# A change to a kernel

A Trainium2 kernel in Tile. Each change is traced through the code before it is run; then its result is given, and at the end why.

## The inputs

From the reference program:

~~~python
D_MODEL = 1024
BATCH = 1
SEQ = 512
DEPTH = 1
CHUNK = 64
QBLK = 128
N_MIXERS = 4
N_MEM = 256
ATT_HEADS = 16
ATT_HD = D_MODEL // ATT_HEADS
ML_HEADS = 4
ML_DK = D_MODEL // 2 // ML_HEADS
ML_DV = D_MODEL // ML_HEADS
GLA_HEADS = 4
GLA_DK = D_MODEL // 2 // GLA_HEADS
GLA_DV = D_MODEL // GLA_HEADS
GLA_RANK = 16
GLA_TAU = 16.0
XA_HEADS = 4
XA_HD = D_MODEL // XA_HEADS
D_FF = 2816
CONV_W = 3
DN_ALPHA = (2.0 * DEPTH) ** 0.25
DN_BETA = (8.0 * DEPTH) ** -0.25
LN_EPS = 1e-5
RMS_EPS = 1e-6
FOX_F_BIAS = 2.0
ML_F_BIAS = 3.0
SB_IN = 3 * D_MODEL
FOX_IN = 3 * D_MODEL + ATT_HEADS
ML_WIDTHS = [ML_HEADS * ML_DK, ML_HEADS * ML_DK, ML_HEADS * ML_DV, ML_HEADS * ML_DV, ML_HEADS, ML_HEADS]
GLA_WIDTHS = [GLA_HEADS * GLA_DK, GLA_HEADS * GLA_DK, GLA_HEADS * GLA_DV, GLA_HEADS * GLA_DV, GLA_RANK]
F32 = jnp.float32
DEPTH_2 = 2
N_A = DEPTH_2 // 2
N_B = DEPTH_2 - N_A
EPS = 1e-6
D_FF_2 = ((8 * D_MODEL + 3 * 256 - 1) // (3 * 256)) * 256
SSM_EXPAND = 2
CONV_W_2 = 4
def setup_inputs(seed=0):
    out = dict(first_inputs(seed))
    for name, value in second_inputs(seed + 1).items():
        if name != "x":
            out[name + "_2"] = value
    return out
def setup_inputs(seed=0):
    import zlib
    import numpy as np
    out = dict(_drawn_inputs(seed))
    spreads = {}
    factors = {'ffn_conv_b': 3.667, 'cmp_pos_k_2': 7.18}
    for name, (base, spread) in spreads.items():
        noise = np.random.default_rng([zlib.crc32(name.encode()), seed]).standard_normal(out[name].shape)
        drawn = base * np.exp(spread * noise) if base else spread * noise
        out[name] = __import__('jax').numpy.asarray(drawn.astype(out[name].dtype))
    for name, factor in factors.items():
        out[name] = (out[name] * factor).astype(out[name].dtype)
    return out
~~~

## The kernel

This version passes the check below. Parts that the changes do not touch are left out, as marked.

~~~python
import math
from contextlib import ExitStack
import numpy as np
import concourse.bass as bass
import concourse.tile as tile
from concourse import mybir
from concourse.masks import make_identity
from concourse._compat import with_exitstack
F32 = mybir.dt.float32
FR = mybir.dt.float32r
BF = mybir.dt.bfloat16
AF = mybir.ActivationFunctionType
ALU = mybir.AluOpType
AX = mybir.AxisListType
P = 128
T = 512
D = 1024
NT = 4
NK = 8
# ... lines 20 to 25 left out
NRAW, NWH = 4, 6
# ... lines 27 to 29 left out
COLS = {}
def _col_layout():
    at = 0
    for name, n in (("ln_g", 24), ("ln_b", 24), ("ffn_conv", 132), ("ffn_conv_b", 44),
                    ("npre_mix", 16), ("npre_ffn", 16), ("npost_mix", 16), ("npost_ffn", 16),
                    ("kv_norm", 8), ("mod_b", 96), ("kv_mod_b", 16), ("c", 8),
                    ("ssm_conv", 96), ("ssm_conv_b", 24), ("ssm_norm", 16), ("ssm_d", 16)):
        COLS[name] = (at, n)
        at += n
    return at
NCOLS = _col_layout()
class Stream:
    def __init__(self, nc, pool, plan, raw_bufs, hl_bufs, ahead):
        self.nc, self.pool, self.plan = nc, pool, plan
        self.rb, self.hb, self.ahead = raw_bufs, hl_bufs, ahead
        self.at = 0
        self.n_dma = 0
        self.n_split = 0
        self.raw = {}
        self.hl = {}
# ... lines 50 to 56 stand in the diff
        w = self.plan[i][2]
        t = self.raw.pop(i)
        h = self.pool.tile([P, 1024], FR, name=f"wh{i}", tag="wh", bufs=self.hb)
        l = self.pool.tile([P, 1024], FR, name=f"wl{i}", tag="wl", bufs=self.hb)
        self.nc.scalar.copy(h[:, :w], t[:, :w])
        self.nc.vector.tensor_sub(l[:, :w], t[:, :w], h[:, :w].bitcast(F32))
        self.hl[i] = (h, l)
    def fill(self, upto):
        upto = min(upto, len(self.plan) - 1)
        while self.n_split <= upto:
            while self.n_dma <= self.n_split:
                self._dma(self.n_dma)
                self.n_dma += 1
            self._split(self.n_split)
            self.n_split += 1
    def group(self, names, aheads):
        at = self.at
        return [self.take(n, a, at) for n, a in zip(names, aheads)]
    def take(self, name, ahead=None, oldest=None):
        i = self.at
        assert self.plan[i][0] == name, (self.plan[i][0], name)
        self.fill(i + (self.ahead if ahead is None else ahead))
        self.at += 1
        oldest = i if oldest is None else oldest
        while self.n_dma < min(self.n_split + self.rb, len(self.plan)):
# ... lines 82 to 85 left out
        return self.hl.pop(i)
def run_gens(*gens):
    live = [[g, float(next(g)), 0.0] for g in gens]
    stuck = set()
    while live:
# ... lines 91 to 93 left out
        try:
            c = next(e[0])
# ... lines 96 to 108 left out
def kernel_body(ctx: ExitStack, tc: tile.TileContext, ins, out, dbg=None):
    nc = tc.nc
    dbg = dbg or {}
    mm = nc.tensor.matmul
    V, S, G = nc.vector, nc.scalar, nc.gpsimd
    cp = ctx.enter_context(tc.tile_pool(name="cp", bufs=1))
    wp = ctx.enter_context(tc.tile_pool(name="wp", bufs=1))
    bp = ctx.enter_context(tc.tile_pool(name="bp", bufs=1))
    sp = ctx.enter_context(tc.tile_pool(name="sp", bufs=4))
    pp = ctx.enter_context(tc.tile_pool(name="pp", bufs=8, space=bass.MemoryType.PSUM))
# ... lines 119 to 124 left out
    def gt(shape=(P, 1024), dt=F32, name="g"):
        return bp.tile(list(shape), dt, name=nm(name), tag="g", bufs=NG)
    def st(shape=(P, 512), dt=F32, name="s"):
        return bp.tile(list(shape), dt, name=nm(name), tag="s", bufs=NS)
    def bank(name="b"):
        return pp.tile([P, 512], F32, name=nm(name), tag="b", bufs=8)
    def small(w, name, bufs=3):
        return sp.tile([P, w], F32, name=nm(name), tag=name, bufs=bufs)
    def xt_pair():
        h = bp.tile([P, NK, T], FR, name=nm("xTh"), tag="xTh", bufs=1)
        l = bp.tile([P, NK, T], FR, name=nm("xTl"), tag="xTl", bufs=1)
        return h, l
    def f(ap):
        return ap.bitcast(F32)
# ... lines 139 to 143 left out
    G.memset(sbmask, 0.0)
    G.affine_select(out=sbmask, in_=sbmask, compare_op=ALU.is_gt, fill=NEG, base=0,
                    pattern=[[-1, P]], channel_multiplier=1)
    mhalf = cp.tile([P, 1], F32, name="mhalf")
    G.memset(mhalf, -0.5)
    onesr = cp.tile([P, P], FR, name="onesr")
    onesf = onesr.bitcast(F32)
    one = st((P, P), name="one")
    G.memset(one, 1.0)
# ... lines 153 to 158 left out
    G.memset(cmaskb, 0.0)
    G.affine_select(out=cmaskb, in_=cmaskb, compare_op=ALU.is_ge, fill=NEG, base=0,
# ... lines 161 to 164 left out
        at = COLS[name][0] + i
# ... lines 166 to 177 left out
    def plan_ffn(up, down, tag):
        u, d = add(tag + "u", up), add(tag + "d", down)
        j0 = 0
        for n in FFN_GROUPS:
            for j in range(j0, j0 + n):
                plan.extend([u[j], u[NFF + j]])
            for h in range(2):
                plan.extend(d[h * 11 + j0 // 2: h * 11 + (j0 + n) // 2])
# ... lines 186 to 197 left out
    plan += add("nsao", "w_nsao")
    plan_ffn("w_f3u", "w_f3d", "f3")
    ws = Stream(nc, wp, plan, NRAW, NWH, 2)
    def mm3(o, lh, ll, rh, rl, start, stop):
        mm(o, lh, rl, start=start, stop=False)
        mm(o, lh, rh, start=False, stop=False)
        mm(o, ll, rh, start=False, stop=stop)
    def split(psrc, h, l, scale=None):
        if scale is None:
            S.copy(h, psrc)
            V.tensor_sub(l, psrc, f(h))
        else:
            S.mul(h, psrc, scale)
            V.scalar_tensor_tensor(l, psrc, scale, f(h), ALU.mult, ALU.subtract)
    def ws_unit(b, u, x, c0, c1):
        h, l = u
        for k in range(NK):
            sl = slice(k * P, (k + 1) * P)
            mm3(b[:, c0:c1], h[:, sl], l[:, sl], x[0][:, k, c0:c1], x[1][:, k, c0:c1],
                k == 0, k == NK - 1)
    def staggered(names, unit, evac, rest):
        us = ws.group(names, [0] * len(names))
        bs = [bank() for _ in us]
        rest = list(rest)
        for q in range(len(us) + 1):
            while rest and rest[0][0] <= q:
                rest.pop(0)[1]()
                if not rest:
                    ws.fill(ws.at + 1)
# ... lines 227 to 232 left out
    def ws_stage(name, n, x, evac, stag=0, tail=None):
        yield n * 5.2
        if stag:
            yield from staggered([name] * stag, [lambda u, b, c: ws_unit(b, u, x, *c)] * stag, evac, tail)
        for q in range(stag, n):
            u = ws.take(name)
# ... lines 239 to 242 left out
    def drive(gen):
        for _ in gen:
            pass
    def ts_mm(b, u, kk, kt, t, start, stop):
        h, l = u
        sl = slice(t * P, (t + 1) * P)
        mm3(b, kt[0][:, sl], kt[1][:, sl], h[:, kk * 512:(kk + 1) * 512],
# ... lines 250 to 256 left out
    def down(name, kts, half0, half1, stages=(), last=True):
        n = len(kts) // 2
        yield n * 10.4
        bs = [bank() for _ in range(NT)]
        for u in range(n):
            while kts[2 * u] is None or kts[2 * u + 1] is None:
                yield None
            w = ws.take(name)
            for t in range(NT):
                for kk in range(2):
                    ts_mm(bs[t], w, kk, kts[2 * u + kk], t, u == 0 and kk == 0, u == n - 1 and kk == 1)
# ... lines 268 to 271 left out
        for u in range(n - nl):
            w = ws.take(name)
            for t in range(NT):
                for kk in range(2):
                    ts_mm(bs[t], w, kk, kts[2 * u + kk], t, u == 0 and kk == 0, u == n - 1 and kk == 1)
# ... lines 277 to 280 left out
        if nl:
            wl = ws.group([name] * nl, [0] * (nl - 1) + [NWH - nl])
        for t in range(NT):
            if nl:
                for i, w in enumerate(wl):
                    u = n - nl + i
                    for kk in range(2):
                        ts_mm(bs[t], w, kk, kts[2 * u + kk], t, u == 0 and kk == 0, u == n - 1 and kk == 1)
# ... lines 289 to 294 left out
    def to_xT(src, t, x, ga, gb):
        sl = slice(t * P, (t + 1) * P)
        x32 = gt((P, NK, P), name="x32")
# ... lines 298 to 304 left out
        for q in range(2):
            ks = slice(4 * q, 4 * q + 4)
            S.copy(x[0][:, ks, sl], x32[:, ks, :])
            V.tensor_sub(x[1][:, ks, sl], x32[:, ks, :], f(x[0][:, ks, sl]))
    def rstd(var, eps, name="rs"):
# ... lines 310 to 312 left out
        G.tensor_tensor(r, ve, mhalf, ALU.pow)
        return r
    def rstd_sum(ss):
        ve = small(1, "ve")
        V.tensor_scalar(ve, ss, 1.0 / D, RMS_EPS, ALU.mult, ALU.add)
        r = small(1, "rs")
        G.tensor_tensor(r, ve, mhalf, ALU.pow)
        return r
    h = [None] * NT
    hsp = tc.dram_tile([T, D], F32, name="hsp")
    modc = cp.tile([P, 112], F32, name="modc")
    cs = cp.tile([P, 8], F32, name="cs")
    class Mods:
        def __init__(self):
# ... lines 327 to 329 left out
            self.raw, self.acc, self.pend = [], None, None
            self.limit, self.idle = 0, 0
        def _load(self, upto):
            while self.loaded < min(upto, len(self.order)):
                r = st(name="mraw")
                nc.scalar.dma_start(r, ins["w_mod"][self.order[self.loaded]])
                self.raw.append(r)
# ... lines 337 to 340 left out
        def _step(self):
# ... lines 342 to 352 left out
            r = self.raw.pop(0)
# ... lines 354 to 374 left out
        def _reduce(self, i, acc):
            b = bank()
            for q in range(4):
                mm(b[:, q:q + 1], acc[:, q * P:(q + 1) * P], onesf[:, 0:1], start=True, stop=True)
# ... lines 379 to 381 left out
    def diag_prep(cl, n):
        gh = sp.tile([P, n], FR, name=nm("gh"), tag="gh", bufs=2)
        gl = small(n, "gl", bufs=2)
# ... lines 385 to 387 left out
        for src in (f(gh), gl):
            d = st((P, n, P), FR, name="dg")
# ... lines 390 to 393 left out
    def diag_rows(ds):
        b = bank()
        for q, d in enumerate(ds):
            mm(b, onesr, d.rearrange("p a b -> p (a b)"), start=q == 0, stop=q == 1)
        return b
    def gate_row(gate, npost):
        name, idx = npost
        gc = small(8, "gc", bufs=2)
        V.tensor_mul(gc, modc[:, gate * 8:gate * 8 + 8], col(name, idx * 8, 8))
        gp = gt(name="gp")
        for hf in range(2):
            ds = diag_prep(gc[:, hf * 4:hf * 4 + 4], 4)
            yield gp
            S.copy(gp[:, hf * 512:(hf + 1) * 512], diag_rows(ds))
        yield gp
    rows = {}
    def row(key, i):
        t = gt(name="row")
# ... lines 412 to 416 left out
    def ln_half(t, b, hf):
        sl = slice(hf * 512, (hf + 1) * 512)
        V.scalar_tensor_tensor(h[t][:, sl], h[t][:, sl], ALPHA, b, ALU.mult, ALU.add)
        if hf == 0:
            stats[t] = small(12, "bst", bufs=5)
        V.bn_stats(stats[t][:, hf * 6:(hf + 1) * 6], h[t][:, sl])
    def ln_stat(t):
        mv = small(2, "mv")
        V.bn_aggr(mv, stats.pop(t))
        stats[t] = mv, rstd(mv[:, 1:2], LN_EPS)
    def ln_norm(t, cut=512):
        mv, r = stats.pop(t)
        xh = gt(name="xh")
# ... lines 430 to 436 left out
    for q in range(4):
        r = wp.tile([P, 1024], F32, name=f"xraw{q}", tag="raw", bufs=NRAW)
        nc.sync.dma_start(r, ins["xT"][:, 2 * q:2 * q + 2, :].rearrange("p k t -> p (k t)"))
        if q == 0:
            ws._dma(0)
            ws.n_dma = 1
        r3 = r.rearrange("p (k t) -> p k t", k=2)
        S.copy(x[0][:, 2 * q:2 * q + 2, :], r3)
        V.tensor_sub(x[1][:, 2 * q:2 * q + 2, :], r3, f(x[0][:, 2 * q:2 * q + 2, :]))
        if q == 0:
            ws._split(0)
            ws.n_split = 1
    vs = [gt(name="v") for _ in range(NT)]
    def v_proj():
        yield 8 * 5.2
        for hf in range(2):
            bs = [bank() for _ in range(NT)]
            for u in range(4):
                w = ws.take("sbv")
# ... lines 456 to 460 left out
            for t in range(NT):
                S.copy(vs[t][:, hf * 512:(hf + 1) * 512], bs[t])
# ... lines 463 to 467 left out
    def sb_dense(j):
        yield 10.4
        for which in range(2):
            w = ws.take("sbqk")
            b = bank()
            for k in range(NK):
                sl = slice(k * P, (k + 1) * P)
                mm3(b, w[0][:, sl], w[1][:, sl], x[0][:, k, :], x[1][:, k, :], k == 0, k == NK - 1)
                if k % 2:
                    yield 1.3
            o = gt((P, 2, T), FR, name="qk")
            split(b, o[:, 0, :], o[:, 1, :])
            qk[j, which] = o
    def sb_a(j):
        yield 2 * 2.2
        q, k = qk.pop((j, 0)), qk.pop((j, 1))
        for hh in range(2):
            r = slice(hh * 64, hh * 64 + 64)
            for gi, grp in enumerate(SB_GRP):
                b = bank()
                at = 0
                for i in grp:
# ... lines 490 to 492 left out
                    mm(o, q[r, 0, tl], k[r, 1, :w], start=True, stop=False)
                    mm(o, q[r, 0, tl], k[r, 0, :w], start=False, stop=False)
                    mm(o, q[r, 1, tl], k[r, 0, :w], start=False, stop=False)
                    mm(b[:, at + w - P:at + w], identb, sbmask, start=False, stop=True)
# ... lines 497 to 513 left out
    def sb_b(j):
        yield 2 * 3.5
        ob = bank()
        for hh in range(2):
            wt = {}
            for grp in ((0,), (1,), (2, 3)):
# ... lines 520 to 527 left out
                S.copy(o[:, :at], b[:, :at])
                at = 0
                for s in grp:
                    wt[s] = o[:, at:at + (NT - s) * P]
# ... lines 532 to 534 left out
            for s in range(NT):
                mm(ob[hh * 64:hh * 64 + 64, s * P:], vs[s][:, c:c + 64], wt[s],
                   start=s == 0, stop=s == NT - 1)
                yield 0.6
        for i in range(NT):
            sk.pop((j, 0, i)), sk.pop((j, 1, i))
        o = gt((P, 2, T), FR, name="att")
        split(ob, o[:, 0, :], o[:, 1, :])
# ... lines 543 to 547 left out
    def mem_dma(eng):
        for q in range(2):
            r = gt((P, 4, 256), name="memraw")
            eng.dma_start(r, ins["memT"][:, 4 * q:4 * q + 4, :])
            memraw.append(r)
    def mem_split():
        memT.clear()
        for r in memraw:
            mh, ml = gt((P, 4, 256), FR, name="mh"), gt((P, 4, 256), FR, name="ml")
            S.copy(mh, r)
# ... lines 558 to 560 left out
    def mem_k():
        yield 8 * 2.6
        for i in range(8):
            w = ws.take("mk")
            b = bank()
            for k in range(NK):
                sl = slice(k * P, (k + 1) * P)
                m = memT[k // 4]
                mm3(b[:, :256], w[0][:, sl], w[1][:, sl], m[0][:, k % 4, :], m[1][:, k % 4, :],
# ... lines 570 to 624 left out
    for it in range(10):
        ws.hook = (lambda i: mods.step(2)) if it < 8 else None
# ... lines 627 to 640 left out
        if it == 9:
            load_h(ins["x"])
            mixo, lst, tail = ln_stage("mixo", att, 0)
# ... lines 644 to 656 left out
    def xa_scores(hp):
# ... lines 658 to 665 left out
        for t in range(NT):
# ... lines 667 to 677 left out
            sm = small(2, "sm")
# ... lines 679 to 697 left out
        for hh in range(2):
# ... lines 699 to 726 left out
    xao, lst, tail = ln_stage("xao", att, 1)
# ... lines 728 to 736 left out
    ws.hook = lambda i: mods.step(2)
    def conv3(b, i):
        c = st(name="c3")
        S.activation(c, b, AF.Identity, bias=col("ffn_conv_b", i), scale=col("ffn_conv", 2 * 44 + i))
# ... lines 741 to 790 left out
        S.activation(xh[t], h[t], AF.Square, accum_out=ss)
# ... lines 792 to 813 left out
    def ada(sc, sh, gname, gidx):
        a = small(8, "adaA", bufs=3)
        V.scalar_tensor_tensor(a, modc[:, sc * 8:sc * 8 + 8], 1.0, col(gname, gidx * 8, 8), ALU.add, ALU.mult)
        return (lambda k: a[:, k:k + 1]), (lambda k: modc[:, sh * 8 + k:sh * 8 + k + 1])
    ws.hook = None
# ... lines 819 to 826 left out
    tail = tails(stages, 1, 4)
# ... lines 828 to 843 left out
        S.activation(xb[r], b[r], AF.Identity, bias=dtb[:, 0:1])
        S.activation(u[r], xb[r], AF.Abs)
        S.activation(u[r], u[r], AF.Exp, scale=-1.0)
# ... lines 847 to 886 left out
        S.activation(c, b, AF.Identity, bias=col("ssm_conv_b", i), scale=col("ssm_conv", 72 + i))
# ... lines 888 to 920 left out
    class Group:
# ... lines 922 to 1025 left out
        def N(self):
            rb = diag_rows(self.ds)
            for j in range(4):
                jj = 4 * self.g + j
                y = yst[jj // 2][:, j % 2, :]
                V.scalar_tensor_tensor(y, y, col("ssm_norm", jj), rb, ALU.mult, ALU.mult)
            xs.pop(2 * self.g), xs.pop(2 * self.g + 1)
    first = [("B", 0), ("dt", 0), ("C", 0), ("x", 0)]
    dtg = dt_steps()
    def first_evac(q, b):
        in_evac(*first[q], b)
        if q == 1:
            next(dtg)
            next(dtg)
    drive(staggered(["ssm" + k for k, _ in first],
                    [lambda u, b, c, m=32 if k == "dt" else P: in_unit(u, b, *c, m) for k, _ in first],
                    first_evac, tail))
    for i in range(1, 4):
        drive(in_dense([("x", i)]))
        if i < 3:
            next(dtg)
    kts = [None] * 16
    def keep(i):
# ... lines 1049 to 1051 left out
        else:
            o = gt((P, 2, T), FR, name="yT")
            hi, lo = o[:, 0, :], o[:, 1, :]
        S.copy(hi, y)
        V.tensor_sub(lo, y, f(hi))
        kts[i] = (hi, lo)
        if i % 2:
            yst.pop(i // 2)
# ... lines 1060 to 1065 left out
    def scan_steps(g):
        q = Gr[g]
        return [
            [q.P] + ([lambda: next(dtg)] if g == 0 else []),
# ... lines 1070 to 1079 left out
    def post_stage(name, kts, gp, ypart, ab, final=None, done=None):
        yg, s0, r1 = {}, {}, {}
        state = {"x": None}
        def half(t, b, hf):
            sl = slice(hf * 512, (hf + 1) * 512)
            if ypart is None:
                y, src = st(name="yg"), b
            else:
                y = src = ypart[t, hf]
                V.tensor_add(y, y, b)
            ss = small(1, "ss0", bufs=10)
            j = st(name="junk")
            S.activation(j, src, AF.Square, accum_out=ss)
            V.tensor_mul(y, src, gp[:, sl])
            yg[t, hf], s0[t, hf] = y, ss
        def half1(t, b):
            half(t, b, 1)
            ss = small(1, "ss")
            V.tensor_tensor(ss, s0.pop((t, 0)), s0.pop((t, 1)), ALU.add)
            r1[t] = rstd_sum(ss)
        def add(t):
            r = r1.pop(t)
            for hf in range(2):
                sl = slice(hf * 512, (hf + 1) * 512)
                V.scalar_tensor_tensor(h[t][:, sl], yg.pop((t, hf)), r, h[t][:, sl], ALU.mult, ALU.add)
            if final is None:
                rms_a(t)
            else:
                final(t)
        def scale(t):
            rms_c(t)
            if done is not None:
                done(t)
        def turn(t):
            if callable(ab):
                ab(t, xh.pop(t))
                return
            if state["x"] is None:
                state["x"] = xt_pair()
            to_xT(xh.pop(t), t, state["x"], *ab)
        stages = [(0, add)] if final else [(1, rms_b), (2, turn), (1, scale), (0, add)]
        return down(name, kts, lambda t, b: half(t, b, 0), half1, stages), state, tails(stages, 1, 4)
    gpg, gps = gate_row(2, ("npost_mix", 0)), []
    for g in range(4):
# ... lines 1124 to 1129 left out
        if g == 3:
            steps[0] += [lambda: next(gpg)]
            steps[1] += [lambda: next(gpg)]
            steps[2] += [lambda: gps.append(next(gpg))]
# ... lines 1134 to 1138 left out
    gen, pst, tail = post_stage("ssmo", kts, gps[0], None, ada(4, 3, "npre_ffn", 0))
    next(gen)
# ... lines 1141 to 1144 left out
    for u in range(6):
# ... lines 1146 to 1148 left out
        for _ in range(2):
            next(gen)
        for go in rest.pop(0):
            go()
    for go in rest.pop(0):
        go()
    mods.until(11)
    ws.hook = lambda i: mods.step(2)
    for i in range(12, 16):
        keep(i)
    for t in range(NT):
        h[t] = gt(name="h")
        G.dma_start(h[t], hsp[t * P:(t + 1) * P, :])
    drive(gen)
    x = pst["x"]
    kts = None
    if "xm0" in dbg:
        for _, go in tail:
# ... lines 1167 to 1170 left out
    def act2(j, which, b, held):
# ... lines 1172 to 1176 left out
        c = held.pop(0)
        V.tensor_mul(c, c, b)
        o = gt((P, 2, T), FR, name="pT")
        split(c, o[:, 0, :], o[:, 1, :])
        return (o[:, 0, :], o[:, 1, :])
    def ffn2(tag, gate, npost, tail, ab, final=None, done=None):
        yp = {}
        for gi, kk in ffn(tag, act2, tail):
            if gi == 2:
                break
            def part(t, b, hf, gi=gi):
                if gi == 0:
                    yp[t, hf] = st(name="yp")
                    S.copy(yp[t, hf], b)
# ... lines 1191 to 1193 left out
        for gp in gate_row(gate, npost):
            pass
        gen, pst, rest = post_stage(tag + "d", kk, gp, yp, ab, final, done)
        drive(gen)
        return pst["x"], rest
    xr = [None] * NT
    def to_raw(src, t):
        xr[t] = gt((P, NK, P), name="xr")
        for q in range(2):
# ... lines 1203 to 1206 left out
            S.copy(xr[t][:, 4 * q:4 * q + 4, :], b.rearrange("p (k t) -> p k t", k=4))
    def affine(t, dst, tmp, ga, gb):
        sl = slice(t * P, (t + 1) * P)
        for k in range(NK):
            if k % 4 < 2:
                S.activation(tmp[:, k, :], xr[t][:, k, :], AF.Identity, bias=gb(k), scale=ga(k))
            else:
                V.tensor_scalar(tmp[:, k, :], xr[t][:, k, :], ga(k), gb(k), ALU.mult, ALU.add)
            if k % 4 == 3:
                ks = slice(k - 3, k + 1)
                S.copy(dst[0][:, ks, sl], tmp[:, ks, :])
                V.tensor_sub(dst[1][:, ks, sl], tmp[:, ks, :], f(dst[0][:, ks, sl]))
    state = {"x": None}
    def kv_after(t, src):
        if state["x"] is None:
            state["x"] = xt_pair()
            state["ab"] = ada(13, 12, "kv_norm", 0)
        to_raw(src, t)
        tmp = gt((P, NK, P), name="x32")
        affine(t, state["x"], tmp, *state["ab"])
# ... lines 1227 to 1230 left out
    _, tail = ffn2("f2", 5, ("npost_ffn", 0), tail, kv_after, done=spill0)
    x = state["x"]
    ws.hook = None
# ... lines 1234 to 1243 left out
    G.memset(camask, 0.0)
    G.affine_select(out=camask, in_=camask, compare_op=ALU.is_ge, fill=NEG, base=0,
                    pattern=[[-1, P]], channel_multiplier=1)
    cpmask = cp.tile([P, NT, 32], BF, name="cpmask")
    G.memset(cpmask, 0.0)
    for t in range(NT):
        G.affine_select(out=cpmask[:, t, :], in_=cpmask[:, t, :], compare_op=ALU.is_ge, fill=NEG,
# ... lines 1251 to 1254 left out
    def kv_evac(cg, t, b):
        if cg == 0:
            kvd[t] = gt((P, 8, 2, 64), name="kvd")
            S.copy(kvd[t], b.rearrange("p (e d) -> p e d", e=8).unsqueeze(2).to_broadcast([P, 8, 2, 64]))
            return
        br = cg - 1
        if br == 0:
            kk_[t] = st((P, 2, 4, 64), name="kk")
        S.copy(kk_[t][:, br], b[:, :256].rearrange("p (e d) -> p e d", e=4))
        if t % 2 == 0:
            vHL[br, t // 2] = gt((P, 2, 4, P), FR, name="vHL")
        v4 = vHL[br, t // 2][:, t % 2]
        src = b[:, 256:].rearrange("p (e d) -> p e d", e=4)
        S.copy(v4[:, :, 0:64], src)
        V.tensor_sub(v4[:, :, 64:128], src, f(v4[:, :, 0:64]))
    wl = ws.group(["wkv"] * 4, [0] * 3 + [2])
    for t in range(NT):
# ... lines 1272 to 1277 left out
        if t < 2:
            tail[t][1]()
    wl = None
    def kv_rest():
        yield 8 * 5.2
        for cg in (1, 2):
            bs = [bank() for _ in range(NT)]
            for u in range(4):
                w = ws.take("wkv")
# ... lines 1287 to 1295 left out
    def cmp_x():
        yield 32 * 0.11
        for ty in range(2):
            xt = [gt((P, 8, 4, 32), name="X") for _ in range(2)]
            G.memset(xt[1][:, :, :, 31:32], 0.0)
            for e in range(4):
# ... lines 1302 to 1305 left out
                for r in range(2):
                    rs = slice(r * 64, r * 64 + 64)
                    v = b[rs].rearrange("p (u l r) -> p r l u", l=8, r=2)[:, r]
                    for ab in range(2):
                        n = 32 - ab
                        V.tensor_tensor(xt[ab][rs, :, e, :n], v[:, :, ab:],
                                        pe[rs, ty, ab].unsqueeze(2).to_broadcast([64, 8, n]), ALU.add)
                yield 0.44
            for ab in range(2):
                xh_, xl_ = gt((P, 8, P), FR, name="XH"), gt((P, 8, P), FR, name="XL")
                v = xt[ab].rearrange("p l e u -> p l (e u)")
                S.copy(xh_, v)
# ... lines 1318 to 1322 left out
    def rotary(v, n, t):
# ... lines 1324 to 1326 left out
        G.tensor_tensor(ta[:, :, 0:8], v[:, :, 8:16], sn[:, 0:8].unsqueeze(1).to_broadcast([P, n, 8]), ALU.mult)
        G.tensor_tensor(ta[:, :, 8:16], v[:, :, 0:8], sn[:, 8:16].unsqueeze(1).to_broadcast([P, n, 8]), ALU.mult)
        G.tensor_tensor(v[:, :, 0:16], v[:, :, 0:16], c, ALU.mult)
        G.tensor_tensor(v[:, :, 0:16], v[:, :, 0:16], ta, ALU.add)
    for t in range(NT):
        rotary(kk_[t].rearrange("p b e d -> p (b e) d"), 8, t)
    qA, qB = ada(7, 6, "npre_mix", 1)
    x = xt_pair()
    KB = st((P, 2, 64), name="KB")
    G.memset(KB, 0.0)
    VB = st((P, 2, P), FR, name="VB")
    hT = {}
    hsd = {}
    def compress(ty):
        b = bank()
        for q in range(4):
            w = ws.take("cmp")
            for i in range(4):
                kt = 4 * q + i
                xh_, xl_ = XX[ty, kt // 8]
                mm3(b[:, :256], xh_[:, kt % 8], xl_[:, kt % 8], w[0][:, i * 256:(i + 1) * 256],
# ... lines 1348 to 1354 left out
    def compress2(ty):
# ... lines 1356 to 1359 left out
        S.copy(hT[ty].rearrange("p a b -> p (a b)"), b[:, :256])
    def compress3():
        b = bank()
        for hf in range(2):
            for q in range(2):
                mm(b[hf * 64:hf * 64 + 64, :P], w2[:, 0, q], hT[0][:, q], start=q == 0, stop=q == 1)
        for gp in range(2):
            S.copy(KB[0:64, gp, 0:32], b[0:64, gp * 64:gp * 64 + 32])
            S.copy(KB[64:128, gp, 32:64], b[64:128, gp * 64 + 32:gp * 64 + 64])
        b = bank()
        for gp in range(2):
            for hf in range(2):
                for q in range(2):
                    mm(b[hf * 64:hf * 64 + 64, gp * 64:gp * 64 + 64], hT[1][:, q, gp * 64:gp * 64 + 64], w2[:, 1, q],
                       start=q == 0, stop=q == 1)
        v = b[:, :P].rearrange("p (g d) -> p g d", g=2)
        S.copy(VB[:, :, 0:64], v)
        V.tensor_sub(VB[:, :, 64:128], v, f(VB[:, :, 0:64]))
# ... lines 1378 to 1380 left out
    def k_stack(br, gp):
        b = bank()
        for t in range(NT):
            nc.tensor.transpose(b[:, t * P:(t + 1) * P],
                                kk_[t][:, br, 2 * gp:2 * gp + 2].rearrange("p e d -> p (e d)"), ident)
        yield
        for hh in range(2):
            o = Kx[br, 2 * gp + hh] = xk[br][:, 2 * hh:2 * hh + 2] if gp else gt((P, 2, T), FR, name="K")
            S.copy(o[hh * 64:hh * 64 + 64, 0], b[hh * 64:hh * 64 + 64])
        yield
        for hh in range(2):
            o = Kx[br, 2 * gp + hh]
            rs = slice(hh * 64, hh * 64 + 64)
            ro = slice(64 - hh * 64, 128 - hh * 64)
            V.tensor_sub(o[rs, 1], b[rs], f(o[rs, 0]))
            G.tensor_copy(o[ro], f(o[rs]))
    qt = [gt(name="q") for _ in range(NT)]
    gts = st((P, NT, 48), name="gts")
    gb = {}
    def gates_mm():
        w = ws.take("nsag")
        b = bank()
        in_unit(w, b, 0, T, 48)
# ... lines 1404 to 1406 left out
    def gates_tr():
        sg = gb.pop(0)
# ... lines 1409 to 1412 left out
    pc, pcT, cs_, qc = {}, {}, {}, {}
    def queries(hf, between):
        w = ws.group(["nsaq"] * 4, [0] * 4)
        hs = slice(hf * 512, (hf + 1) * 512)
        def turn(t):
            b = bank()
            for pr in range(4):
                nc.tensor.transpose(b[:, pr * P:(pr + 1) * P],
                                    qt[t][:, hf * 512 + pr * P:hf * 512 + (pr + 1) * P], ident)
            qc[t] = st(name="qc")
            S.copy(qc[t], b)
            rotary(qt[t][:, hs].rearrange("p (e d) -> p e d", e=8), 8, t)
        for t in range(NT):
# ... lines 1426 to 1430 left out
            S.mul(qt[t][:, hs], b, 0.125)
# ... lines 1432 to 1436 left out
    def cmp_scores(hf, t):
        tp, i = t // 2, t % 2
        if i == 0:
            cs_[hf, tp] = bank("cs")
            mm(cs_[hf, tp].rearrange("p (t e c) -> p t e c", t=2, e=8), identb,
               cpmask[:, 2 * tp:2 * tp + 2].unsqueeze(2).to_broadcast([P, 2, 8, 32]), start=True, stop=False)
        b, q = cs_[hf, tp], qc.pop(t)
        for pr in range(4):
            at = i * 256 + pr * 64
            mm(b[:, at:at + 64], q[:, pr * P:(pr + 1) * P], KB[:, hf], start=False, stop=i == 1 and pr == 3)
    def cmp_soft_a(hf, tp):
        b = cs_.pop((hf, tp)).rearrange("p (e c) -> p e c", e=16)
# ... lines 1449 to 1455 left out
    def cmp_soft_b(hf, tp):
        p = pc[hf, tp]
        sm = small(16, "csm", 2)
        V.tensor_reduce(sm, p, AX.X, ALU.add)
        V.tensor_scalar(sm, sm, 1e-30, None, ALU.max)
        V.reciprocal(sm, sm)
        g3 = gts[:, 2 * tp:2 * tp + 2, 24 * hf:24 * hf + 24].rearrange("p t (e b) -> p t e b", b=3)[:, :, :, 0]
        V.tensor_tensor(sm.rearrange("p (t e) -> p t e", t=2), sm.rearrange("p (t e) -> p t e", t=2), g3, ALU.mult)
        G.tensor_tensor(p, p, sm.unsqueeze(2).to_broadcast([P, 16, 32]), ALU.mult)
    def cmp_turn(hf, q):
# ... lines 1466 to 1470 left out
        if q:
            pc.pop((hf, 0)), pc.pop((hf, 1))
        yield
        o = pcT[2 * hf + q] = spare(1, "pcT")
        S.copy(o[:, 0, :], b)
        yield
        V.tensor_sub(o[:, 1, :], b, f(o[:, 0, :]))
    def spare(q, name):
        return wp.tile([P, 2, T], FR, name=nm(name), tag=("wh", "wl", "raw")[q], bufs=(NWH, NWH, NRAW)[q])
    Qs, sc, pt, nx, px, ob = {}, {}, {}, {}, {}, {}
    kts = [None] * 8
    sbank = []
    def q_stack(pr):
        b = bank()
        for t in range(NT):
            nc.tensor.transpose(b[:, t * P:(t + 1) * P], qt[t][:, pr * P:(pr + 1) * P], ident)
        yield
        o = Qs[pr] = spare(0, "Qs")
        for hh in range(2):
            rs = slice(hh * 64, hh * 64 + 64)
            S.copy(o[rs, hh], b[rs])
        yield
        for hh in range(2):
            rs = slice(hh * 64, hh * 64 + 64)
            ro = slice(64 - hh * 64, 128 - hh * 64)
            V.tensor_sub(o[ro, hh], b[rs], f(o[rs, hh]))
    A_GRP = ((3,), (0, 2), (1,))
    def at_s(it, q):
        pr, hh, br = it
        K = Kx[br, 2 * (pr // 4) + hh]
        qs = Qs[pr][:, hh]
        b = sbank[q]
        at = 0
        for i in A_GRP[q]:
# ... lines 1505 to 1507 left out
            mm(o, qs[:, tl], K[:, 1, :w], start=True, stop=False)
            mm(o, qs[:, tl], K[:, 0, :w], start=False, stop=False)
            mm(b[:, at + w - P:at + w], identb, camask, start=False, stop=True)
# ... lines 1511 to 1514 left out
        at = 0
        for i in A_GRP[q]:
            w = (i + 1) * P
            V.tensor_reduce(nx[it][:, i:i + 1], sbank[q][:, at:at + w], AX.X, ALU.max, negate=True)
            at += w
    def at_x(it, q):
        if q == 0:
            px[it] = {}, small(4, "asm", 4), gt(name="p")
        tiles, sm, big = px[it]
        p = big[:, q * 512:(q + 1) * 512] if q < 2 else st((P, 256), name="p")
        at = 0
        for i in A_GRP[q]:
            w = (i + 1) * P
            S.activation(p[:, at:at + w], sbank[q][:, at:at + w], AF.Exp, bias=nx[it][:, i:i + 1],
                         accum_out=sm[:, i:i + 1])
            tiles[i] = p[:, at:at + w]
            at += w
    def at_g(it):
        pr, hh, br = it
        sm = px[it][1]
        V.reciprocal(sm, sm)
# ... lines 1536 to 1549 stand in the diff
        for s_ in T_GRP[q]:
            for i in range(s_, NT):
                nc.tensor.transpose(b[:, at + (i - s_) * P:at + (i - s_ + 1) * P],
                                    tiles[i][:, s_ * P:(s_ + 1) * P], ident)
            at += (NT - s_) * P
        if q == 0:
            pt[it] = []
        if q == 2:
            px.pop(it)
        pt[it].append((b, at))
    def at_l(it):
        banks, pt[it] = pt[it], {}
        for q, (grp, (b, at)) in enumerate(zip(T_GRP, banks)):
            o = spare(q, "pT")
            split(b[:, :at], o[:, 0, :at], o[:, 1, :at])
            at = 0
            for s_ in grp:
                w = (NT - s_) * P
                pt[it][s_] = o[:, 0, at:at + w], o[:, 1, at:at + w]
                at += w
    def at_v(it):
# ... lines 1571 to 1603 stand in the diff
            at_s(it, q)
            at_m(it, q)
        for q in range(len(A_GRP)):
            at_x(it, q)
        at_g(it)
        at_r(it)
    def first_scores():
        sbank.extend(bank("sc") for _ in A_GRP)
        probs(items[0])
        at_r0(items[0])
        at_r2(items[0])
    def whole(gen, *a):
        return lambda: drive(gen(*a))
    items = [(pr, hh, br) for pr in range(8) for hh in range(2) for br in range(2)]
    queries(0, [[lambda: compress2(0)], [lambda: compress2(1)], [compress3, whole(k_stack, 0, 0)],
                [whole(k_stack, 1, 0)]])
    hT.clear(), hsd.clear(), XX.clear()
    gates_mm()
    for t in range(NT):
        cmp_scores(0, t)
    ws.rb = 1
    queries(1, [[gates_tr, lambda: cmp_soft_a(0, 0), lambda: cmp_soft_a(0, 1), lambda: cmp_exp(0, 0),
                 lambda: cmp_exp(0, 1), whole(q_stack, 0)],
                [lambda: cmp_scores(1, 0), first_scores, lambda: cmp_soft_b(0, 0), lambda: cmp_soft_b(0, 1)],
                [lambda: cmp_scores(1, 1), lambda: probs(items[1]), lambda: cmp_soft_a(1, 0),
                 lambda: cmp_exp(1, 0), whole(q_stack, 1)],
                [lambda: cmp_scores(1, 2), whole(cmp_turn, 0, 0), whole(cmp_turn, 0, 1)]])
    cmp_scores(1, 3)
    xk = xt_pair()
    for q in range(len(A_GRP)):
        at_s(items[2], q)
        at_m(items[2], q)
    cmp_soft_a(1, 1)
# ... lines 1637 to 1645 stand in the diff
        at(1, at_t, 0)
        if gen:
            drive(gen)
            gen = None
        for q in range(len(A_GRP)):
            at(3, at_x, q)
            at(4, at_s, q)
            at(4, at_m, q)
            if q < 2:
                at(1, at_t, q + 1)
            if q == 0:
                at(2, at_r2)
# ... lines 1658 to 1674 stand in the diff
    for t in range(NT):
        kk_[t] = None
    ws.rb = NRAW
# ... lines 1678 to 1686 stand in the diff
    if "xm1" in dbg:
        for _, go in tail:
            go()
        for t in range(NT):
            nc.sync.dma_start(dbg["xm1"][t * P:(t + 1) * P, :], h[t])
        return
    def store(t):
        nc.sync.dma_start(out[t * P:(t + 1) * P, :], h[t])
    ffn2("f3", 11, ("npost_ffn", 1), tail, None, final=store)
def _ws(w):
    k, m = w.shape
    return w.reshape(k // P, P, m // P, P).transpose(2, 1, 0, 3).reshape(m // P, P, k // P * P)
def _ts(w):
    k, n = w.shape
    return w.reshape(k // 256, 2, P, n // 512, 512).transpose(3, 0, 2, 1, 4).reshape(-1, P, 1024)
def _cols(a):
    return np.ascontiguousarray(a, dtype=np.float32).reshape(-1, P).T
def layout(i):
    i = {k: np.asarray(v) for k, v in i.items()}
    a = {}
    x = i["x"].reshape(T, D)
    a["x"] = x
    a["xT"] = x.T.reshape(NK, P, T).transpose(1, 0, 2)
    a["memT"] = i["mem"].reshape(256, D).T.reshape(NK, P, 256).transpose(1, 0, 2)
# ... lines 1711 to 1732 left out
    order = [(2 * gp + r) * 4 + j for gp in range(2) for j in range(4) for r in range(2)]
# ... lines 1734 to 1740 left out
    ang = np.arange(T, dtype=np.float32)[:, None] * inv[None, :].astype(np.float32)
# ... lines 1742 to 1749 left out
    parts = {
        "ln_g": i["ln_g"], "ln_b": i["ln_b"], "ffn_conv": i["ffn_conv"], "ffn_conv_b": i["ffn_conv_b"],
        "npre_mix": i["norm_pre_mix_2"], "npre_ffn": i["norm_pre_ffn_2"],
        "npost_mix": i["norm_post_mix_2"], "npost_ffn": i["norm_post_ffn_2"],
# ... lines 1754 to 1760 left out
    return {k: np.ascontiguousarray(v) for k, v in a.items()}
def kernel(**inputs):
# ... lines 1763 to 1768 left out
    for name, a in arrays.items():
        feed[f"in_{name}_dram"] = a
        ins[name] = nc.dram_tensor(f"in_{name}_dram", a.shape, mybir.dt.from_np(a.dtype), kind="ExternalInput").ap()
    out = nc.dram_tensor("out_0_dram", (T, D), F32, kind="ExternalOutput").ap()
# ... lines 1773 to 1775 left out
    return r.results[0]["out_0_dram"].reshape(1, T, D)
~~~

## The check

Each version is built for the chip and then run in the instruction-level simulator with its race detector on. The run must end, and the outputs must be finite and agree with the reference within bounds. A version can fail by a data race, a semaphore race, a deadlock, NaN or inf, wrong values, a read of memory that it has not written, or a refusal by the build. The simulator fills memory that was never written with NaN and refuses most reads of bytes that still belong to an earlier tile. Tile gives a tile its slot at its first write; tiles of one tag take their slots in the order in which the code first writes them, while other ready work may be reordered; a deadlock over slots is found when the kernel is built.

## Change 1, to the kernel above

~~~diff
--- before.py
+++ after.py
@@ -50,7 +50,7 @@
         self.hook = None
     def _dma(self, i):
         name, ap, w = self.plan[i]
-        t = self.pool.tile([P, 1024], F32, name=f"raw{i}", tag="raw", bufs=self.rb)
+        t = self.pool.tile([P, 1024], F32, name=f"raw{i}", tag="raw", bufs=NRAW)
         self.nc.sync.dma_start(t[:, :w], ap)
         self.raw[i] = t
     def _split(self, i):
@@ -1536,14 +1536,15 @@
         V.tensor_tensor(sm, sm, gts[:, :, 3 * (2 * pr + hh) + 1 + br], ALU.mult)
     def at_r(it):
         tiles, sm, _ = px[it]
-        for i in (3, 1):
+        for i in (3, 1) if it[0] > 1 else (1,):
             G.tensor_scalar(tiles[i], tiles[i], sm[:, i:i + 1], None, ALU.mult)
     def at_r2(it):
         tiles, sm, _ = px[it]
         V.tensor_scalar(tiles[2], tiles[2], sm[:, 2:3], None, ALU.mult)
     def at_r0(it):
         tiles, sm, _ = px[it]
-        S.mul(tiles[0], tiles[0], sm[:, 0:1])
+        for i in (0,) if it[0] > 1 else (0, 3):
+            S.mul(tiles[i], tiles[i], sm[:, i:i + 1])
     T_GRP = ((0,), (1,), (2, 3))
     def at_t(it, q):
         tiles, b, at = px[it][0], tbank[q], 0
@@ -1571,33 +1572,30 @@
         pr, hh, br = it
         e = 2 * (pr // 4) + hh
         if br == 0:
-            o = ob[0] = bank()
+            o = ob[pr, hh] = bank()
             rs = slice(32 * (2 * (pr % 2) + hh), 32 * (2 * (pr % 2) + hh) + 32)
-            blk = pcT[pr // 2]
-            mm(o, VB[rs, pr // 4], blk[rs, 1], start=True, stop=False)
-            mm(o, VB[rs, pr // 4], blk[rs, 0], start=False, stop=False)
-        o = ob[0]
+            mm3(o[0:64], VB[rs, pr // 4, 0:64], VB[rs, pr // 4, 64:128], pcT[pr // 2][rs, 0], pcT[pr // 2][rs, 1],
+                True, False)
+        o = ob[pr, hh]
         wt = pt.pop(it)
         for s_ in range(NT):
             v = vHL[br, s_ // 2][:, s_ % 2, e]
-            mm(o[:, s_ * P:], v, wt[s_][1], start=False, stop=False)
-            mm(o[:, s_ * P:], v, wt[s_][0], start=False, stop=br == 1 and s_ == NT - 1)
+            mm3(o[0:64, s_ * P:], v[:, 0:64], v[:, 64:128], wt[s_][0], wt[s_][1], False, br == 1 and s_ == NT - 1)
     def at_c(it):
         pr, hh, br = it
-        if br == 0:
-            return
-        o = ob[0]
-        if hh == 0:
-            ob["o"] = st(name="o32")
-        tmp = st(name="oc")
-        S.copy(tmp[0:64], o[64:128])
-        V.tensor_add(ob["o"][hh * 64:hh * 64 + 64], o[0:64], tmp[0:64])
+        if br:
+            if hh == 0:
+                ob[pr] = st(name="o32")
+            S.copy(ob[pr][hh * 64:hh * 64 + 64], ob.pop((pr, hh))[0:64])
     def at_o(it):
         pr, hh, br = it
         if hh and br:
-            k = gt((P, 2, T), FR, name="oT")
-            S.copy(k[:, 0, :], ob["o"])
-            (G if pr < 7 else V).tensor_sub(k[:, 1, :], ob["o"], f(k[:, 0, :]))
+            o, k = ob.pop(pr), gt((P, 2, T), FR, name="oT")
+            if pr < 7:
+                G.tensor_copy(k[:, 0, :], o)
+                G.tensor_sub(k[:, 1, :], o, f(k[:, 0, :]))
+            else:
+                split(o, k[:, 0, :], k[:, 1, :])
             kts[pr] = (k[:, 0, :], k[:, 1, :])
     def probs(it):
         for q in range(len(A_GRP)):
@@ -1637,9 +1635,12 @@
     more = {0: (k_stack, 0, 1), 1: (q_stack, 2), 3: (k_stack, 1, 1), 5: (q_stack, 3), 6: (cmp_turn, 1, 0),
             7: (cmp_turn, 1, 1), 9: (q_stack, 4), 13: (q_stack, 5), 17: (q_stack, 6), 21: (q_stack, 7)}
     late = {-1: [lambda: cmp_exp(1, 1)], 0: [lambda: cmp_soft_b(1, 0)], 1: [lambda: cmp_soft_b(1, 1)]}
-    gen = None
+    gen, gp8, nsao = None, gate_row(8, ("npost_mix", 1)), []
+    def nsao_start():
+        nsao.extend(post_stage("nsao", kts, gp, None, ada(10, 9, "npre_ffn", 1)))
+        next(nsao[0])
     tbank = [bank("tp") for _ in T_GRP]
-    for n in range(-1, len(items) + 1):
+    for n in range(-1, len(items)):
         def at(k, what, *a):
             if 0 <= n + k < len(items):
                 what(items[n + k], *a)
@@ -1658,17 +1659,27 @@
         if n in more:
             gen = more[n][0](*more[n][1:])
             next(gen)
+        if n > 28:
+            next(nsao[0])
         at(0, at_v)
+        if n > 28:
+            next(nsao[0])
         at(3, at_g)
         at(1, at_l)
-        at(-1, at_o)
         at(2, at_r0)
         at(3, at_r)
         if gen:
             next(gen)
         at(0, at_c)
+        at(0, at_o)
         for go in late.get(n, []):
             go()
+        if 23 <= n < 26:
+            gp = next(gp8)
+        if 26 <= n < 29:
+            ws.fill(ws.at + n - 26)
+        if n == 28:
+            nsao_start()
     sbank = tbank = None
     qt = None
     Kx.clear(), vHL.clear(), pcT.clear()
@@ -1678,9 +1689,7 @@
     for t in range(NT):
         h[t] = gt(name="h")
         G.dma_start(h[t], hsp[t * P:(t + 1) * P, :])
-    for gp in gate_row(8, ("npost_mix", 1)):
-        pass
-    gen, pst, tail = post_stage("nsao", kts, gp, None, ada(10, 9, "npre_ffn", 1))
+    gen, pst, tail = nsao
     drive(gen)
     x = pst["x"]
     kts = None
~~~

### Trace

1. Hunks in order.
   - `_dma`: the buffer count of tag `raw` becomes the constant `NRAW` (4).
   - `at_r`/`at_r0`: for `pr` 0 and 1 the scaling of `tiles[3]` moves from GpSimd to ScalarE.
   - `at_v`: the bank's key is `ob[pr, hh]`; outputs go to `o[0:64]` by `mm3`.
   - `at_c`: one copy PSUM to `o32`; `oc` goes.
   - `at_o`: the split runs on GpSimd for `pr < 7`, and through `split` for 7.
   - Loop: ends at n=31, `at_o` is at offset 0, the gate row runs at n=23..25, `ws.fill` at 26..28, and the output projection begins at 28..31 (tags `b`, `wh`, `wl`, `raw`, `g`, `s`).
   - After the loop: gate row and `post_stage` are replaced by `nsao`.

2. `raw` count. `ws.rb = 1` holds during the loop. With `gates_mm` at index i, `take` (ahead 2) splits through i+2 and loads until `n_dma` is i+7, as far as the printed loop shows. `queries(1)` needs splits only to i+4, so loading under `rb` 1 was not needed there. At n=28 `ws.fill` does load under `rb` 1, and `NRAW` keeps the count equal to the 4 that `spare` passes for the tag. It agrees.

3. Scaling. Is any tile scaled twice or not at all? For item (0,0,0): `first_scores` calls `probs` (hence `at_r`: tile 1), `at_r0` (tiles 0 and 3), `at_r2` (tile 2). For item 1: `probs`, then n=-1 gives `at(2, at_r0)`. For item 8 (pr 2): `at_r` does 3 and 1, `at_r0` does 0. Each tile is scaled once. `at_t` of an item comes at iteration item-1, `at_r0` at item-2, so scaling precedes the transposes. `sm` is finished in `at_g` at item-3. That order holds for the first, middle and last items.

4. `at_v` arithmetic. Previously the stationary operand was [hi|lo], 128 columns, and the halves were added later. Now `mm3(o, lh, ll, rh, rl)` gives hi·lo, hi·hi and lo·hi. Only lo·lo is lost, as in every other `mm3` here. Arguments: `VB[..., 0:64]` is high and `64:128` low, as written in `compress3`; `pcT[...][rs, 0]` is high and `[rs, 1]` low, as `cmp_turn` writes. `v[:, 0:64]` and `v[:, 64:128]` match `kv_evac`. `wt[s_]` is (high, low).

5. Accumulation flags. The first matmul of br=0 has start=True over `o[0:64]`, all 512 columns; it clears the bank's bits on quadrants 0 and 1, per the Trainium skill's PSUM page, and sets those columns. Later matmuls at `s_*P:` add with no start. For s_=3 the width is 128. The stop falls on br=1, s_=3. Only partitions 0..63 are read afterwards, so the unwritten half of the bank is never touched. Row tiles: the K=32 matmuls from `rs` are followed by K=128 ones, whose rows include `rs`; they share row groups and matmuls complete in order.

6. `at_c`, `at_o`. At (pr,0,1) `ob[pr]` is made and rows 0..63 are written; at (pr,1,1) rows 64..127 are written; then `at_o` in the same iteration pops it. Both halves are written before the read. Keys: int `pr` against tuple `(pr, hh)`, no clash. The popped bank was made at br=0 one iteration earlier.

   GpSimd legality: `o` is `st` in SBUF and `k` is `gt` in SBUF, so no PSUM operand. Does the GpSimd copy round to float32r? Its output dtype is FR, like that of `S.copy`, and the remainder is taken from `f(k[:, 0, :])`, so whatever is stored is compensated. The Trainium skill does not say how the cast rounds; if it did not round, precision would suffer. For pr 7 ScalarE and VectorE do it. The last `at_o` is at n=31, which the shortened range includes.

7. Gate row. `gate_row` yields three times: after the first `diag_prep`, after half 0's copy with half 1's preparation, after half 1's copy. n=23, 24, 25 take exactly these, so `gp` is full before `nsao_start` at n=28. The inputs `modc` columns 64..71, and 72..87 for `ada(10, 9, ...)`, must be ready before the loop: the printed loop and the lines to the old call contain no modulation step, so nothing that fills them was skipped by moving earlier.

8. PSUM banks, 8 in all. At n=23..25: `sbank` 3, `tbank` 3, `ob` 1, one for `diag_rows`: 8. The bank of `q_stack(7)` ends when driven at n=22.

   n=29: are four banks free for `down`? `at_s` ends at n=27 (items[31]) and the last read of `sbank` is `at_x` at n=28. Live: `tbank` 3 and `ob[7, 0]` 1; four are left for `bs`. Are the `sbank` slots held because the list still refers to them? Releases depend on accessors, not on the Python name: `Qs` keeps eight tiles of tag `wh` (6 slots) with no printed pop, and the base version builds. At n=30 `ob[7, 1]` needs a bank; `ob[7, 0]` was read out by `at_c` at n=29. 3 + 4 + 1 = 8. It fits exactly, and each needed release hangs on earlier code.

9. `wh`/`wl`, 6 slots each. `wl`: `pcT[3]` lives to n=30.
   - n=26: `pcT[3]`, pT of 27, one split.
   - n=28: `pcT[3]`, pT 29, three splits: 5.
   - n=29: u=0's `take` fills to at+2, already done. If u=1 also comes, split 3 is added while split 0 is finished: `pcT[3]`, pT 29, splits 1, 2, 3, then pT 30: 6.

   `wh` has `Qs[7]` in place of `pcT[3]`, and only until n=27. `raw`: two pT tiles (29, 30), one loaded ahead, one being split: at most 4. No slot waits on a later instruction.

10. Early starts of `down`. `nsao_start` stops at `yield n * 10.4`. Six further `next` calls follow at n=29..31. Where exactly the inner yields fall is left out. Unit 3 needs `kts[7]`, filled by `at_o` at n=31 after that iteration's last `next`; until then `yield None` is given, so the generator cannot finish and raise. `kts[0..6]` are filled by n=27. `half`, `add` and `h` are reached only in `drive(gen)`, after `h[t]` is loaded. `xt_pair` in `turn` comes after the last use of `xk`.

11. Tag `g`: `gp` appears at n=23, after the four `qt` tiles had their last read at n=21, and before `kts[6]` and `kts[7]`. The count stays under that of n=11, when `K` tiles and `qt` lived together. Tag `s`: the two `dg` tiles come when `oc` is gone and `qc` long read; NS is left out.

12. Weighing. No printed line gives a fault. The riskiest new access is the four-bank allocation of `down` at n=29 beside `tbank` and `ob`; it closes with the last `sbank` read, `at(3, at_x, q)` at n=28. The remaining doubts are the hidden yields and GpSimd's float32r copy. The forecast is a pass.

Verdict before the run: it passes the check (chance of passing: 80 in 100).

### Result

The version passed the check.

## Why change 1 passed

A near version deadlocked:

~~~text
DeadlockException: Deadlock detected!
Tile pT_2034_16794 (needed by I-16795, InstTensorCopy from kernel.py::207) is waiting for a slot of tag 'raw' of pool 'wp' (bufs=4); all of that tag's slots are held by raw285_16744, raw286_16746, raw287_16748, raw288_16750.
If the tiles on a line above must be live at the same time, raise bufs= for their tag or give some of them another tag.
  line 1774, in kernel: with _tile.TileContext(nc) as tc:
~~~

From that version to this one:

~~~diff
--- before.py
+++ after.py
@@ -1572,20 +1572,29 @@
         pr, hh, br = it
         e = 2 * (pr // 4) + hh
-        if (hh, br) == (0, 0):
-            ob[pr] = bank()
-        o = ob[pr][hh * 64:hh * 64 + 64]
         if br == 0:
+            o = ob[pr, hh] = bank()
             rs = slice(32 * (2 * (pr % 2) + hh), 32 * (2 * (pr % 2) + hh) + 32)
-            mm3(o, VB[rs, pr // 4, 0:64], VB[rs, pr // 4, 64:128], pcT[pr // 2][rs, 0], pcT[pr // 2][rs, 1],
+            mm3(o[0:64], VB[rs, pr // 4, 0:64], VB[rs, pr // 4, 64:128], pcT[pr // 2][rs, 0], pcT[pr // 2][rs, 1],
                 True, False)
+        o = ob[pr, hh]
         wt = pt.pop(it)
         for s_ in range(NT):
             v = vHL[br, s_ // 2][:, s_ % 2, e]
-            mm3(o[:, s_ * P:], v[:, 0:64], v[:, 64:128], wt[s_][0], wt[s_][1], False, br == 1 and s_ == NT - 1)
+            mm3(o[0:64, s_ * P:], v[:, 0:64], v[:, 64:128], wt[s_][0], wt[s_][1], False, br == 1 and s_ == NT - 1)
+    def at_c(it):
+        pr, hh, br = it
+        if br:
+            if hh == 0:
+                ob[pr] = st(name="o32")
+            S.copy(ob[pr][hh * 64:hh * 64 + 64], ob.pop((pr, hh))[0:64])
     def at_o(it):
         pr, hh, br = it
         if hh and br:
-            k = gt((P, 2, T), FR, name="oT")
-            split(ob.pop(pr), k[:, 0, :], k[:, 1, :])
+            o, k = ob.pop(pr), gt((P, 2, T), FR, name="oT")
+            if pr < 7:
+                G.tensor_copy(k[:, 0, :], o)
+                G.tensor_sub(k[:, 1, :], o, f(k[:, 0, :]))
+            else:
+                split(o, k[:, 0, :], k[:, 1, :])
             kts[pr] = (k[:, 0, :], k[:, 1, :])
     def probs(it):
@@ -1629,5 +1638,4 @@
     gen, gp8, nsao = None, gate_row(8, ("npost_mix", 1)), []
     def nsao_start():
-        ws.rb = NRAW
         nsao.extend(post_stage("nsao", kts, gp, None, ada(10, 9, "npre_ffn", 1)))
         next(nsao[0])
@@ -1663,4 +1671,5 @@
         if gen:
             next(gen)
+        at(0, at_c)
         at(0, at_o)
         for go in late.get(n, []):
@@ -1668,6 +1677,4 @@
         if 23 <= n < 26:
             gp = next(gp8)
-        if n == 26:
-            ws.rb = 2
         if 26 <= n < 29:
             ws.fill(ws.at + n - 26)
@@ -1679,4 +1686,5 @@
     for t in range(NT):
         kk_[t] = None
+    ws.rb = NRAW
     for t in range(NT):
         h[t] = gt(name="h")
~~~

The weakest place is tag `raw`, four slots shared by weight loads and by `spare(2, "pT")` in `at_l`. When `down` takes its first unit at n=29, `while self.n_dma < min(self.n_split + self.rb, len(self.plan))` decides how many unsplit loads join the pT tiles.

The near version put `ws.rb = NRAW` in `nsao_start`, so that `take` could load four units past the last split. The message shows this: raw285 to raw288 hold all four slots and a pT copy waits. A load's slot comes free only through its `_split`, which for raw285 is written in a later `take`, likely after the waiting copy; with each engine held to its written order (`tc.manual_schedule()`, among the lines left out), neither side moves; the message does not name that half of the cycle.

Here `ws.rb` stays 1 until `ws.rb = NRAW` after the loop, when every pT has been written. The n=29 `take` loads one unit past the last split; with two pT tiles and one load being split, that is at most four. `bufs=NRAW` keeps the tag's declared count at 4 whatever `ws.rb` is.

The deciding rule, slots taken at first write and in code order within a tag, is the stated check, and it decides here together with the engines' written order under `tc.manual_schedule()`; the counts come from the code. The bank and `o32` changes also differ between the two versions, but the message does not involve them.

The trace in hindsight. The forecast was right. Step 9 decided it: for `raw`, "two pT tiles (29, 30), one loaded ahead, one being split: at most 4" is the count that the near version broke with four loads ahead. Step 2 had the lines behind it, `ws.rb = 1` through the loop against `NRAW` slots. Step 8's bank total, 3 + 4 + 1 = 8, recounts correctly.

Step 10 rested on left-out yields, step 11 on a comparison with n=11 and the unseen NG and NS. The pass settles that these slots suffice at build and that the simulator accepts the GpSimd float32r copy of step 6; how the chip rounds it was not run.

To carry over. When prefetched loads share a tag with tiles still being made, count the loads issued ahead of their release at each overlapping trip, and check that they fit the tag's slots beside the other tiles, or that the prefetch depth is raised only after the last of the other tiles is written.
